# A change to a kernel

A Trainium2 kernel in Tile. Each change is traced through the code before it is run; then its result is given, and at the end why.

## The inputs

From the reference program:

~~~python
D_MODEL = 1024
BATCH = 1
SEQ = 128
DEPTH = 2
DEC_BATCH = 1
DEC_SEQ = 512
PAST_LEN = 128
GRID_W = 64
RET_HEADS = 8
RET_DK = 64
RET_DV = 64
RET_QK = RET_HEADS * RET_DK
RET_WIDTH = RET_HEADS * RET_DV
RET_CHUNK = 128
RET_DECAY_OFFSET = 5.0
MLA_HEADS = 8
MLA_NOPE = 64
MLA_ROPE = 32
MLA_V = 64
MLA_WIDTH = MLA_HEADS * MLA_V
Q_RANK = 256
KV_RANK = 128
D_MIX = RET_WIDTH + MLA_WIDTH
IN_COLS = 2 * RET_QK + 2 * RET_WIDTH + Q_RANK + KV_RANK + MLA_ROPE
D_FF = ((8 * D_MODEL // 3 + 255) // 256) * 256
N_MOD = 6
ROPE_BASE = 10000.0
ATTN_BLOCK = 128
EPS = 1e-6
kernel_name = 'hybrid_retention_mla_diffusion_step'
_drawn_inputs = setup_inputs
def setup_inputs(seed: int = 0) -> dict:
    key = jax.random.key(seed)
    keys = jax.random.split(key, 32)
    def nrm(i, shape, scale):
        return jax.random.normal(keys[i], shape, jnp.float32) * scale
    def gain(i, shape):
        return 1.0 + 0.05 * jax.random.normal(keys[i], shape, jnp.float32)
    decay_base = RET_DECAY_OFFSET + jnp.arange(RET_HEADS, dtype=jnp.float32)
    st_shape = (DEC_BATCH, DEPTH, RET_HEADS, RET_DK, RET_DV)
    return {
        'x_prompt': nrm(0, (BATCH, SEQ, D_MODEL), 1.0),
        'x_sample': nrm(1, (DEC_BATCH, DEC_SEQ, D_MODEL), 1.0),
        'cache_ckv': nrm(2, (DEC_BATCH, DEPTH, PAST_LEN, KV_RANK), 1.0),
        'cache_krope': nrm(3, (DEC_BATCH, DEPTH, PAST_LEN, MLA_ROPE), 1.0),
        'state_ret_fwd': nrm(4, st_shape, 0.5),
        'state_ret_bwd': nrm(5, st_shape, 0.5),
        'c': nrm(6, (DEC_BATCH, D_MODEL), 1.0),
        'c_ctx': nrm(7, (D_MODEL,), 1.0),
        'w_mod': nrm(8, (DEPTH, D_MODEL, N_MOD * D_MODEL), 0.5 * D_MODEL ** -0.5),
        'b_mod': nrm(9, (DEPTH, N_MOD * D_MODEL), 0.02),
        'g_norm_mix': gain(10, (DEPTH, D_MODEL)),
        'g_norm_ffn': gain(11, (DEPTH, D_MODEL)),
        'w_in': nrm(12, (DEPTH, D_MODEL, IN_COLS), D_MODEL ** -0.5),
        'g_q_a': gain(13, (DEPTH, Q_RANK)),
        'w_q_b': nrm(14, (DEPTH, Q_RANK, MLA_HEADS * (MLA_NOPE + MLA_ROPE)), Q_RANK ** -0.5),
        'g_kv_a': gain(15, (DEPTH, KV_RANK)),
        'w_kv_b': nrm(16, (DEPTH, KV_RANK, MLA_HEADS * (MLA_NOPE + MLA_V)), KV_RANK ** -0.5),
        'g_qn': gain(17, (DEPTH, MLA_NOPE)),
        'g_qr': gain(18, (DEPTH, MLA_ROPE)),
        'g_kn': gain(19, (DEPTH, MLA_NOPE)),
        'g_kr': gain(20, (DEPTH, MLA_ROPE)),
        'ret_p_fwd': decay_base + nrm(21, (DEPTH, RET_HEADS), 0.1),
        'ret_p_bwd': decay_base + nrm(22, (DEPTH, RET_HEADS), 0.1),
        'g_ret_gn': gain(23, (DEPTH, RET_WIDTH)),
        'b_ret_gn': nrm(24, (DEPTH, RET_WIDTH), 0.02),
        'w_o': nrm(25, (DEPTH, D_MIX, D_MODEL), D_MIX ** -0.5),
        'w_ffn_in': nrm(26, (DEPTH, D_MODEL, 2 * D_FF), D_MODEL ** -0.5),
        'w_ffn_out': nrm(27, (DEPTH, D_FF, D_MODEL), D_FF ** -0.5),
    }
def setup_inputs(seed=0):
    import zlib
    import numpy as np
    out = dict(_drawn_inputs(seed))
    spreads = {}
    factors = {'cache_ckv': 6.494,
     'cache_krope': 8.0,
     'state_ret_fwd': 3.18,
     'state_ret_bwd': 3.065,
     'g_norm_ffn': 2.885,
     'g_q_a': 8.0,
     'g_qn': 8.0,
     'g_qr': 8.0,
     'g_kn': 8.0,
     'g_ret_gn': 6.182,
     'b_ret_gn': 8.0}
    for name, (base, spread) in spreads.items():
        noise = np.random.default_rng([zlib.crc32(name.encode()), seed]).standard_normal(out[name].shape)
        drawn = base * np.exp(spread * noise) if base else spread * noise
        out[name] = __import__('jax').numpy.asarray(drawn.astype(out[name].dtype))
    for name, factor in factors.items():
        out[name] = (out[name] * factor).astype(out[name].dtype)
    return out
~~~

## The kernel

This version passes the check below. Parts that the changes do not touch are left out, as marked.

~~~python
from contextlib import ExitStack
import concourse.bass as bass
import concourse.tile as tile
from concourse import mybir
from concourse._compat import with_exitstack
F32 = mybir.dt.float32
F32R = mybir.dt.float32r
I32 = mybir.dt.int32
U32 = mybir.dt.uint32
AF = mybir.ActivationFunctionType
ALU = mybir.AluOpType
AX = mybir.AxisListType
P = 128
D = 1024
NL = 2
H = 8
NT = 5
TT = NT * P
KD = D // P
DFF = 2816
NFF = DFF // P
CHUNKS = ((0, 4), (4, 8), (8, 12), (12, 16), (16, 20), (20, 22))
EPS = 1e-6
# ... lines 24 to 29 stand in the diff
AHEAD = 6
FIRST_MOD = (((0, 128, 0),), ((128, 384, 0),), ((384, 512, 0), (512, 640, 1)))
RET = ("iigggiiigg",
       "riiririri",
       "ririririi")
PRO = "aiaiapaiippbibcpppbhbhch"
ATT = ("hcphpspsschpmcspcpmTssTTmnTTscsnn",
       "phhppstsptpstshvptstvTTnvTmsvTsmvnTnm",
       "pspptthhtpptssptvhsmvvvssvTTTnTTsnnmm",
       "thshvhtsststmvwTvtsvsvsTmTmTwT")
C_MIX, C_FFN, C_QA, C_KVA, C_RG, C_RB, C_QN, C_KN = 0, 8, 16, 18, 19, 23, 27, 28
def ffn_out_units(c0, c1):
# ... lines 42 to 50 stand in the diff
    for b in range(i, c1 - c0):
        o += [(1, b), (7, b - 1), (5, b), (3, b - 1), (6, b), (4, b - 1), (2, b)]
    return [(j, c0 + b) for j, b in o]
def stream():
# ... lines 55 to 62 stand in the diff
    for k in range(4):
        u.append(("in_low", k, 832))
    for r in range(4):
        u.append(("in_rg", r, 1024))
    for r in range(4):
        for k in range(4):
            u.append(("in_ret", (r, k), 768))
    for p in range(4):
        u.append(("kvq", p, 640))
    for q in range(4):
        for k in range(2):
            u.append(("w_o", (q, k), 1024))
    for c0, c1 in CHUNKS:
        for f in range(c0, c1):
            for g in range(2):
                u.append(("ffn_in", (f, g), 1024))
        for half in range(2):
            for k in ffn_out_units(c0, c1):
                u.append(("ffn_out", (half, k), 1024))
# ... lines 82 to 89 left out
):
    nc = tc.nc
    V, S, PE, GP = nc.vector, nc.scalar, nc.tensor, nc.gpsimd
# ... lines 93 to 102 left out
    def nm(s):
        cnt[0] += 1
        return f"{s}_{cnt[0]}"
    def big(shape, s, dt=F32):
        t = sl.tile([P, 1280], dt, tag="sl", name=nm(s))
        return view(t, shape)
# ... lines 109 to 127 left out
    def ps1(s):
        return p1.tile([P, 512], F32, tag="b1", name=nm(s))
    def ps2(s):
        return p2.tile([P, 1024], F32, tag="b2", name=nm(s))
# ... lines 132 to 142 left out
    S.activation(out=sc_e, in_=cond_t, func=AF.Exp, scale=-1.0)
    V.tensor_scalar(out=sc_e, in0=sc_e, scalar1=1.0, scalar2=None, op0=ALU.add)
    V.reciprocal(out=sc_e, in_=sc_e)
    V.tensor_tensor(out=sc_e, in0=sc_e, in1=cond_t, op=ALU.mult)
    scv = cp.tile([P, KD, 2, 16], F32, name="scv")
    V.tensor_copy(out=scv, in_=sc_e.unsqueeze(3).broadcast_to([P, KD, 2, 16]))
# ... lines 149 to 154 left out
    gt_d = [[dp.tile([2, D], F32, name=f"gt_d{l}_{i}") for i in range(2)] for l in range(NL)]
    def gemv_steps(l, g, wide=True, ahead=0):
        both = ps2("gemv") if wide else None
        acc = both[:, :512] if wide else ps1("gemv")
        raws = {}
        def load(k):
            for i in range(2):
                if wide:
                    raw = big([P, 1024], "wm")
# ... lines 164 to 167 left out
                raws[k, i] = raw
# ... lines 169 to 172 left out
        for k in range(KD):
            if k + ahead < KD:
                load(k + ahead)
            for j in range(4):
                PE.matmul(acc[32 * j:32 * j + 32, :], lhsT=scv[:, k].rearrange("p a b -> p (a b)"),
                          rhs=raws[k, j // 2][:, 512 * (j % 2):512 * (j % 2) + 512], start=(k == 0), stop=(k == KD - 1),
# ... lines 179 to 185 left out
        V.tensor_tensor(out=rows, in0=acc, in1=bm, op=ALU.add)
        tr = both[:, 512:] if wide else ps1("gemvT")
        for c in range(4):
            PE.transpose(tr[:, c * P:(c + 1) * P], rows[:, c * P:(c + 1) * P], ident)
# ... lines 190 to 200 left out
    def first_half(i, dst):
        both = ps2("gemv")
        acc, tr = both[:64, :512], both[:, 512:768]
        raws = []
        for k in range(KD):
            raw = big([P, 1024], "wm")
            nc.sync.dma_start(out=raw, in_=w_mod[0, k * P:(k + 1) * P, i * 1024:i * 1024 + 1024])
            raws.append(raw)
# ... lines 209 to 213 left out
        for k in range(KD):
            for j in range(2):
                PE.matmul(acc[32 * j:32 * j + 32, :], lhsT=scv[:, k].rearrange("p a b -> p (a b)"),
                          rhs=raws[k][:, 512 * j:512 * j + 512], start=(k == 0), stop=(k == KD - 1),
                          tile_position=(0, 32 * j))
        rows = slot([P, 512], "rows")
        V.tensor_tensor(out=rows[:64], in0=acc, in1=bm[:64], op=ALU.add)
        for c in range(4):
            PE.transpose(tr[:, c * 64:(c + 1) * 64], rows[:64, c * P:(c + 1) * P], ident[:64, :64])
        src = tr.rearrange("p (c j s r) -> p j c s r", c=4, j=2, s=2, r=16)
        V.tensor_copy(out=dst.rearrange("p (j c) s -> p j c s", j=2), in_=src[:, :, :, :, 0])
        yield
    def run(gen):
        for _ in gen:
# ... lines 228 to 230 left out
    for l in range(NL):
        off = 0
        for kind, args, w in weight_units():
            where[l, kind, args] = (off, w)
            off += P * w
        items += [(l, kind, args) for kind, args in stream()]
    state = {"load": 0, "next": 0}
    raws = {}
    sums = {}
    ready = []
    done = set()
# ... lines 242 to 249 stand in the diff
        raws[l, kind, args] = raw
    def load_item(l, kind, args):
# ... lines 252 to 277 stand in the diff
    def prefetch(n):
        while state["next"] < len(items):
            l, kind, args = items[state["next"]]
            if sum(cost(r[0]) for r in ready) + cost(kind) > n:
                break
            while state["load"] < min(len(items), state["next"] + (4 if kind == "prod" else 2)):
                load_item(*items[state["load"]])
                state["load"] += 1
            state["next"] += 1
            if kind == "prod":
                hi, lo = make_product(l, *args)
            else:
                raw = raws.pop((l, kind, args))
                w = where[l, kind, args][1]
                hi, lo = wgt("wh", F32R)[:, :w], wgt("wl", F32R)[:, :w]
                S.copy(out=hi, in_=raw)
                (nc.gpsimd if kind in ("kvq", "w_o") else V).tensor_tensor(out=lo, in0=raw, in1=f(hi), op=ALU.subtract)
            ready.append((kind, args, hi, lo))
    def take(n, kind, args=None):
        while len(ready) < n:
            prefetch(sum(cost(r[0]) for r in ready) + 2)
        got = [ready.pop(0) for _ in range(n)]
        for g in got:
            assert g[0] == kind, (g[0], kind)
            assert args is None or g[1] == args, (g[1], args)
        return [(g[2], g[3]) for g in got]
    def mm3(ps, a, b, first, last, more=False):
        (ah, al), (bh, bl) = a, b
        PE.matmul(ps, lhsT=ah, rhs=bh, start=first, stop=False, skip_group_check=more)
        PE.matmul(ps, lhsT=ah, rhs=bl, start=False, stop=False, skip_group_check=more)
        PE.matmul(ps, lhsT=al, rhs=bh, start=False, stop=last, skip_group_check=more)
    def rsqrt_of(v, w):
        y = small(w, "ry")
        a = small(w, "ra")
        V.tensor_scalar(out=y.bitcast(I32), in0=v.bitcast(I32), scalar1=-0.5, scalar2=1597463007.0,
                        op0=ALU.mult, op1=ALU.add)
        if w == 1:
            V.tensor_scalar(out=v, in0=v, scalar1=-0.5, scalar2=None, op0=ALU.mult)
            for _ in range(3):
# ... lines 317 to 319 left out
        for _ in range(3):
# ... lines 321 to 324 left out
    def rsqrt_act(v, w):
        y = small(w, "ry")
        a = small(w, "ra")
        S.activation(out=y, in_=v, func=AF.Ln)
        S.activation(out=y, in_=y, func=AF.Exp, scale=-0.5)
        V.scalar_tensor_tensor(out=a, in0=y, scalar=-0.5, in1=y, op0=ALU.mult, op1=ALU.mult)
        V.tensor_tensor(out=a, in0=a, in1=v, op=ALU.mult)
        V.scalar_tensor_tensor(out=y, in0=a, scalar=1.5, in1=y, op0=ALU.add, op1=ALU.mult)
# ... lines 333 to 335 left out
    xs_next = [[slot([P, 512], "x") for _ in range(2)] for _ in range(NT)]
    def load_x0():
        for t in ORDER:
            for h in range(2):
                c = slice(h * 512, (h + 1) * 512)
# ... lines 341 to 363 left out
    def log_gammas():
# ... lines 365 to 372 left out
        V.tensor_scalar(out=pc, in0=pr, scalar1=-100.0, scalar2=120.0, op0=ALU.max, op1=ALU.min)
        V.tensor_scalar(out=n_t, in0=pc, scalar1=magic, scalar2=None, op0=ALU.add)
        V.tensor_scalar(out=n_t, in0=n_t, scalar1=magic, scalar2=None, op0=ALU.subtract)
        V.tensor_tensor(out=f_t, in0=n_t, in1=pc, op=ALU.subtract)
        ln2 = 0.6931471805599453
        S.activation(out=w_t, in_=n_t, func=AF.Exp, scale=-ln2)
        V.tensor_scalar(out=w_t, in0=w_t, scalar1=1.0 + 2.0 ** -8, scalar2=None, op0=ALU.mult)
        V.tensor_scalar(out=w_t.bitcast(U32), in0=w_t.bitcast(U32), scalar1=0x7F800000, scalar2=None,
                        op0=ALU.bitwise_and)
# ... lines 382 to 384 left out
        V.tensor_scalar(out=e_t, in0=f_t, scalar1=coef[8], scalar2=None, op0=ALU.mult)
        for i in range(7, 0, -1):
            V.scalar_tensor_tensor(out=e_t, in0=e_t, scalar=coef[i], in1=f_t, op0=ALU.add, op1=ALU.mult)
        V.scalar_tensor_tensor(out=e_t, in0=e_t, scalar=1.0, in1=w_t, op0=ALU.add, op1=ALU.mult)
        om, es, s_t, s2 = tiny("lg_om"), tiny("lg_es"), tiny("lg_s"), tiny("lg_s2")
        V.tensor_scalar(out=om, in0=e_t, scalar1=-1.0, scalar2=1.0, op0=ALU.mult, op1=ALU.add)
        S.activation(out=LG, in_=om, func=AF.Ln)
        V.tensor_scalar(out=es, in0=e_t, scalar1=0.5, scalar2=None, op0=ALU.min)
        V.tensor_scalar(out=s_t, in0=es, scalar1=-1.0, scalar2=2.0, op0=ALU.mult, op1=ALU.add)
        V.reciprocal(out=s_t, in_=s_t)
        V.tensor_tensor(out=s_t, in0=s_t, in1=es, op=ALU.mult)
        V.tensor_tensor(out=s2, in0=s_t, in1=s_t, op=ALU.mult)
        at = tiny("lg_at")
        V.tensor_scalar(out=at, in0=s2, scalar1=1.0 / 17.0, scalar2=None, op0=ALU.mult)
        for i in (15, 13, 11, 9, 7, 5, 3):
            V.scalar_tensor_tensor(out=at, in0=at, scalar=1.0 / i, in1=s2, op0=ALU.add, op1=ALU.mult)
        V.scalar_tensor_tensor(out=at, in0=at, scalar=1.0, in1=s_t, op0=ALU.add, op1=ALU.mult)
        V.tensor_scalar(out=at, in0=at, scalar1=-2.0, scalar2=None, op0=ALU.mult)
        msk = tiny("lg_msk").bitcast(U32)
        V.tensor_scalar(out=msk, in0=e_t, scalar1=0.5, scalar2=None, op0=ALU.is_le)
        V.copy_predicated(out=LG, mask=msk, data=at)
# ... lines 406 to 409 left out
        S.activation(out=G128, in_=LGP, func=AF.Exp, scale=float(P))
    ST = [cp.tile([P, 4, 64], F32, name=f"st{d}") for d in range(2)]
    x_d = dp.tile([TT, D], F32, name="x_d")
    def x_src(l, t, h):
        c = slice(h * 512, (h + 1) * 512)
# ... lines 415 to 417 left out
    def tok(t):
        return slice(t * P, (t + 1) * P)
    def new_T():
        return [[big([P, 2, TT], n, F32R) for _ in range(4)] for n in ("Th", "Tl")]
    def Tk(T, k, c):
        return T[0][k // 2][:, k % 2, c], T[1][k // 2][:, k % 2, c]
    def inv_rms(xs):
        ms = small(2, "ms")
        for h in range(2):
            S.activation(out=junk, in_=xs[h], func=AF.Square, scale=1.0 / 32.0, accum_out=ms[:, h:h + 1])
        v = small(1, "v")
        V.scalar_tensor_tensor(out=v, in0=ms[:, 0:1], scalar=EPS, in1=ms[:, 1:2], op0=ALU.add, op1=ALU.add)
        return rsqrt_of(v, 1)
    def normed(xs, t, xn, r, wide=False):
        both = ps2("nT") if wide else None
        for h in range(2):
            V.tensor_scalar(out=xn[h], in0=xs[h], scalar1=r, scalar2=None, op0=ALU.mult)
            ps = both[:, h * 512:(h + 1) * 512] if wide else ps1("nT")
            for kk in range(4):
                PE.transpose(ps[:, kk * P:(kk + 1) * P], xn[h][:, kk * P:(kk + 1) * P], ident)
            yield h, ps.rearrange("p (a b) -> p a b", a=4)
    def norm_mod(xs, t, G, SH, shc, T, r):
        s = 1 if t == 4 else 0
        for h, ps in normed(xs, t, xs, r):
            tmp = slot([P, 4, P], "htmp")
            for kk in range(4):
# ... lines 444 to 447 left out
                else:
                    S.activation(out=tmp[:, kk], in_=ps[:, kk], func=AF.Identity,
                                 scale=G[:, k, s:s + 1], bias=SH[:, shc + k, s:s + 1])
            for j in range(2):
                th, tl = T[0][2 * h + j][:, :, tok(t)], T[1][2 * h + j][:, :, tok(t)]
                S.copy(out=th, in_=tmp[:, 2 * j:2 * j + 2])
                V.tensor_tensor(out=tl, in0=tmp[:, 2 * j:2 * j + 2], in1=f(th), op=ALU.subtract)
    def norm_quarters(xs, t, G, SH, shc, B):
        s = 1 if t == 4 else 0
        xn = [slot([P, 512], "xn") for _ in range(2)]
        cols = []
        for th in range(2):
            a, b = max(t * P, th * HT), min(t * P + P, th * HT + HT)
            if a < b:
                cols.append((th, slice(a - th * HT, b - th * HT), slice(a - t * P, b - t * P)))
        for h, ps in normed(xs, t, xn, inv_rms(xs), True):
            for kk in range(4):
                k = 4 * h + kk
                for th, dc, sc in cols:
                    if kk < 2:
                        V.tensor_scalar(out=B[h][th][:, kk, dc], in0=ps[:, kk, sc], scalar1=G[:, k, s:s + 1],
                                        scalar2=SH[:, shc + k, s:s + 1], op0=ALU.mult, op1=ALU.add)
                    else:
                        S.activation(out=B[h][th][:, kk, dc], in_=ps[:, kk, sc], func=AF.Identity,
                                     scale=G[:, k, s:s + 1], bias=SH[:, shc + k, s:s + 1])
    def first_norm(xs, X):
        for t in ORDER:
            for h, ps in normed(xs[t], t, xs[t], inv_rms(xs[t])):
                S.copy(out=X[2 * h][:, :, tok(t)], in_=ps[:, 0:2])
                V.tensor_copy(out=X[2 * h + 1][:, :, tok(t)], in_=ps[:, 2:4])
    def first_scale(X, G):
        for j in range(4):
            for kk in range(2):
                k = 2 * j + kk
                for a, b, s in ((0, 512, 0), (512, 640, 1)):
                    x = X[j][:, kk, a:b]
                    if kk == 0:
                        V.tensor_scalar(out=x, in0=x, scalar1=G[:, k, s:s + 1], scalar2=None, op0=ALU.mult)
                    else:
                        S.activation(out=x, in_=x, func=AF.Copy, scale=G[:, k, s:s + 1])
    def first_shift(X, SH, T):
        for g in FIRST_MOD:
            for j in range(4):
                for kk in range(2):
                    k = 2 * j + kk
                    for a, b, s in g:
                        x, sh = X[j][:, kk, a:b], SH[:, k, s:s + 1]
                        hi, lo = T[0][j][:, kk, a:b], T[1][j][:, kk, a:b]
                        S.activation(out=hi, in_=x, func=AF.Identity, bias=sh)
                        V.scalar_tensor_tensor(out=lo, in0=x, scalar=sh, in1=f(hi), op0=ALU.add, op1=ALU.subtract)
    def gain(l, g_col, sc_chunk, name):
        G = lp.tile([P, KD, 2], F32, tag=name, name=nm(name))
        V.scalar_tensor_tensor(out=G, in0=modT[l][:, sc_chunk:sc_chunk + KD, :], scalar=1.0,
                               in1=gc_t[:, l, g_col:g_col + KD].unsqueeze(2).broadcast_to([P, KD, 2]),
                               op0=ALU.add, op1=ALU.mult)
# ... lines 503 to 532 left out
    for l in range(NL):
        mT = modT[l]
        gl = gc_t[:, l]
        if l == 0:
# ... lines 537 to 539 left out
            scale, shift = first_half(1, mT[:, 8:16]), first_half(0, mT[:, 0:8])
# ... lines 541 to 557 left out
        def in_tok_mm(ws, t, w, ps):
            assert (l, "T", t) in done
            n = KD // len(ws)
            for k in range(KD):
                wh, wl = ws[k // n]
# ... lines 563 to 656 left out
        V.scalar_tensor_tensor(out=GQK, in0=gl[:, C_QN:C_QN + 1], scalar=96.0 ** -0.5, in1=gl[:, C_KN:C_KN + 1],
                               op0=ALU.mult, op1=ALU.mult)
# ... lines 659 to 668 left out
        V.tensor_copy(out=cosg[:, 1, :, 1], in_=cosg[:, 1, :, 0])
        ident8 = slot([P, P], "ident8")
        V.tensor_scalar(out=ident8, in0=ident, scalar1=0.125, scalar2=None, op0=ALU.mult)
# ... lines 672 to 691 left out
        V.tensor_scalar(out=KDt, in0=KDt, scalar1=0.125, scalar2=None, op0=ALU.mult)
# ... lines 693 to 696 left out
        S.copy(out=cc_[:, 0], in_=craw)
        V.tensor_tensor(out=cc_[:, 1], in0=craw, in1=f(cc_[:, 0]), op=ALU.subtract)
# ... lines 699 to 702 left out
        V.tensor_reduce(out=sm0, in_=S0, axis=AX.X, op=ALU.add)
        V.tensor_scalar(out=sm0, in0=sm0, scalar1=-1.0 / 64.0, scalar2=None, op0=ALU.mult)
        V.tensor_tensor(out=S0, in0=S0, in1=sm0.unsqueeze(2).broadcast_to([P, 8, 64]), op=ALU.add)
# ... lines 706 to 715 left out
        def in_ret_steps(r):
            ws = take(4, "in_ret")
# ... lines 718 to 766 left out
        def ret_steps(u):
# ... lines 768 to 773 left out
            both = ps2("rT")
# ... lines 775 to 802 left out
            both = ps2("rS")
# ... lines 804 to 814 left out
            if u < 4:
                qd = []
                for d in range(2):
                    q_ = slot([P, 4, P], "qd")
                    GP.tensor_tensor(out=q_, in0=qT.rearrange("p (c n) -> p c n", c=4),
# ... lines 820 to 822 left out
            ov = ps1("ov")
            for i in range(4):
                c = slice(i * P, (i + 1) * P)
                for a in range(2):
                    PE.matmul(ov[64 * a:64 * a + 64, c], lhsT=blk(2, i)[:, 64 * a:64 * a + 64], rhs=sps[a][:, i],
                              start=True, stop=(u == 4), tile_position=(0, 64 * a))
                if u < 4:
                    for d in range(2):
                        for a in range(2):
                            rows = slice(64 * a, 64 * a + 64)
                            PE.matmul(ov[rows, c], lhsT=ST[d][rows, i], rhs=qd[d][rows, i], start=False, stop=(d == 1),
                                      tile_position=(64 * a, 64 * a))
            yield 2.8
            if u < 4:
                cat[u] = big([P, 2, TT], "cat", F32R)
            group_norm(ov, u)
            yield 0.9
        def final_state_steps():
            for d in range(2):
                vd = slot([P, 512], "vdp")
                decayed(vd, PV, d, 0, H)
                U = ps1("UP")[:, :256].rearrange("p (r e) -> p r e", r=4)
                for r in range(4):
                    for a in range(2):
                        c = slice(r * P + 64 * a, r * P + 64 * a + 64)
                        PE.matmul(U[64 * a:64 * a + 64, r], lhsT=PK[:, c], rhs=vd[:, c], start=True, stop=True,
                                  tile_position=(0, 64 * a))
                so = slot([P, 4, 64], "so")
                S.copy(out=so, in_=U)
# ... lines 852 to 856 left out
        def pair_steps(p):
            (wh, wl), = take(1, "kvq")
            KH = big([P, 6, 2, 96], "KH")
# ... lines 860 to 863 left out
            for g in range(3):
                ps = ps1("kvb")
                for j in range(2):
# ... lines 867 to 872 left out
                    mm3(ps[:, 256 * j:256 * j + 256], a, (wh[:, :256], wl[:, :256]), True, True)
                kv = ps.rearrange("p (t a e) -> p t a e", t=2, a=2)
                S.copy(out=KH[:, 2 * g:2 * g + 2, :, 0:64], in_=kv[:, :, :, 0:64])
                S.copy(out=VS[:, 2 * g:2 * g + 2], in_=kv[:, :, :, 64:128])
                S.activation(out=jk[:, 4 * g:4 * g + 4], in_=ps.rearrange("p (a e) -> p a e", a=4)[:, :, 0:64],
                             func=AF.Square, scale=0.125)
                yield 0.7
            v = small(32, "kv")
            V.tensor_reduce(out=v[:, 0:12], in_=jk, axis=AX.X, op=ALU.add)
# ... lines 882 to 887 left out
            for t0, n in ((0, 2), (2, 2), (4, 1)):
                ps = ps1("qb")[:, :192 * n]
                for j in range(n):
                    for k in range(2):
                        c = slice(256 + 192 * k, 448 + 192 * k)
                        mm3(ps[:, 192 * j:192 * j + 192], (qa[k][:, 0, tok(t0 + j)], qa[k][:, 1, tok(t0 + j)]),
                            (wh[:, c], wl[:, c]), k == 0, k == 1)
                S.copy(out=QH[:, t0:t0 + n].rearrange("p a b c -> p (a b c)"), in_=ps)
                S.activation(out=jq[:, 2 * t0:2 * t0 + 2 * n], in_=ps.rearrange("p (a e) -> p a e", e=96),
                             func=AF.Square, scale=0.125)
# ... lines 898 to 900 left out
            V.tensor_reduce(out=v[:, 12:22], in_=jq[:, :, 0:64], axis=AX.X, op=ALU.add)
            V.tensor_reduce(out=v[:, 22:32], in_=jq[:, :, 64:96], axis=AX.X, op=ALU.add)
# ... lines 903 to 921 left out
            if p < 3:
                prefetch(2)
            yield 0.1
        KT, QTh, PKQ = {}, {}, {}
        def head_steps(h):
            p, a = h // 2, h % 2
            KH, QH = KHs[p], QHs[p]
            kq = big([P, 2, TT], "kT", F32R)
            ps = ps1("kT")[:96]
            for i in range(4):
                PE.transpose(ps[:, i * P:(i + 1) * P], KH[:, i, a], ident)
            S.copy(out=kq[:96, 0, :512], in_=ps)
            V.tensor_tensor(out=kq[:96, 1, :512], in0=ps, in1=f(kq[:96, 0, :512]), op=ALU.subtract)
            yield 0.45
            ps = ps1("qT")[:96]
            for i in range(4):
                PE.transpose(ps[:, i * P:(i + 1) * P], QH[:, i, a], ident)
            qh, ql = slot([P, 512], "qh", F32R), slot([P, 512], "ql", F32R)
            S.activation(out=qh[:96], in_=ps, func=AF.Copy, scale=GQK[:96])
            V.scalar_tensor_tensor(out=ql[:96], in0=ps, scalar=GQK[:96], in1=f(qh[:96]),
                                   op0=ALU.mult, op1=ALU.subtract)
            yield 0.45
            ps = ps1("kTc")[:96]
            for i, src in enumerate((KH[:, 4, a], KH[:, 5, a], QH[:, 4, a])):
                PE.transpose(ps[:, i * P:(i + 1) * P], src, ident)
            S.copy(out=kq[:96, 0, 512:], in_=ps[:, 0:P])
            V.tensor_tensor(out=kq[:96, 1, 512:], in0=ps[:, 0:P], in1=f(kq[:96, 0, 512:]), op=ALU.subtract)
            if a == 0:
                PKQ[p] = slot([P, 2, 2, P], "pkq")
            S.copy(out=PKQ[p][:96, a, 0], in_=ps[:, P:2 * P])
            S.activation(out=PKQ[p][:96, a, 1], in_=ps[:, 2 * P:3 * P], func=AF.Copy, scale=GQK[:96])
# ... lines 953 to 955 left out
        def softmax_steps(h):
            kq, (qh, ql) = KT[h], QTh[h]
            Ps[h] = [None] * 2
            for t in range(4):
                ps = ps2("S")
                for n in range(2):
                    ks = slice(n * 320, n * 320 + 320)
                    mm3(ps[:, 192 + 320 * n:512 + 320 * n], (qh[:96, tok(t)], ql[:96, tok(t)]),
# ... lines 964 to 966 left out
                V.tensor_reduce(out=nm_, in_=s, axis=AX.X, op=ALU.max, negate=True)
                if t % 2 == 0:
                    Ps[h][t // 2] = big([P, 2, TT], "P")
# ... lines 970 to 973 left out
                GP.tensor_tensor(out=p, in0=p, in1=sm.broadcast_to([P, TT]), op=ALU.mult)
# ... lines 975 to 979 left out
        def pt_steps(h):
            assert all((l, "P", h, t) in done for t in range(4))
            PTs[h] = []
            for kt in range(5):
                pt = ps1("PT")
                for t in range(4):
                    PE.transpose(pt[:, t * P:(t + 1) * P], Ps[h][t // 2][:, t % 2, kt * P:(kt + 1) * P], ident)
                sb = slot([P, 512], "PTs")
                S.copy(out=sb, in_=pt)
                PTs[h].append(sb)
                yield 0.45
        def pv_steps(p):
            o = ps1("po")
            for kt in range(5):
                for a in range(2):
                    PE.matmul(o[64 * a:64 * a + 64, :], lhsT=value(p, kt, a), rhs=PTs[2 * p + a][kt],
# ... lines 996 to 998 left out
            split(cat[4 + p], slice(0, 512), o)
            yield 0.9
        def prompt_steps(p):
            assert 2 * p + 1 in KT
            cat[4 + p] = big([P, 2, TT], "cat", F32R)
            ps = ps1("Sp")[:, :256]
            for a in range(2):
                PE.matmul(ps[:, a * P:(a + 1) * P], lhsT=PKQ[p][:96, a, 1], rhs=PKQ[p][:96, a, 0], start=True, stop=True)
            nm_ = small(2, "nmax")
            V.tensor_reduce(out=nm_, in_=ps.rearrange("p (h k) -> p h k", h=2), axis=AX.X, op=ALU.max, negate=True)
# ... lines 1009 to 1016 left out
            pt = ps1("PTp")[:, :256]
            for a in range(2):
                PE.transpose(pt[:, a * P:(a + 1) * P], pp[:, a], ident)
            sb = slot([P, 256], "PTps")
            S.copy(out=sb, in_=pt)
            o = ps1("pop")[:, :P]
            for a in range(2):
                PE.matmul(o[64 * a:64 * a + 64, :], lhsT=value(p, 5, a), rhs=sb[:, a * P:(a + 1) * P],
                          start=True, stop=True, tile_position=(0, 64 * a))
            split(cat[4 + p], slice(512, 640), o)
# ... lines 1027 to 1033 left out
        def w_o_steps():
            for n in range(1, 4):
                prefetch(2 * n)
# ... lines 1037 to 1041 left out
                  n=head_steps(2 * p + 2) if p < 3 else none, t=pt_old, T=pt_steps(2 * p), v=pv_old,
                  m=prompt_steps(p), c=tail, w=w_o_steps() if p == 3 else none)
            pt_old, pv_old = pt_steps(2 * p + 1), pv_steps(p)
        run(pt_old)
        run(pv_old)
        xs = [None] * NT
        gtb = {}
        def apply_gate(ps, t, cs):
            s = 1 if t == 4 else 0
            h = cs.start // 512
            c = slice(cs.start - 512 * h, cs.stop - 512 * h)
# ... lines 1053 to 1064 stand in the diff
            xs[t] = []
            for h in range(2):
                x = slot([P, 512], "x")
                nc.sync.dma_start(out=x, in_=x_src(l, t, h))
                xs[t].append(x)
        for q in range(2):
            ws = take(2, "w_o")
            prefetch(LOOK)
            for t in ORDER:
                wo_mm(ws, q, t)
        G2 = gain(l, C_FFN, 32, "G2")
        ws = take(4, "w_o")
        B = [[big([P, 4, HT], "B") for _ in range(2)] for _ in range(2)]
        M = {j: [big([P, 4, HT], n, F32R) for n in ("Mh", "Ml")] for j in (1, 2)}
        def operand(j, src, c, neg=False):
            hi, lo = M[j][0][:, :, c], M[j][1][:, :, c]
            if neg:
                S.activation(out=hi, in_=src, func=AF.Copy, scale=-1.0)
                V.scalar_tensor_tensor(out=lo, in0=src, scalar=-1.0, in1=f(hi), op0=ALU.mult, op1=ALU.subtract)
# ... lines 1084 to 1160 stand in the diff
        seen = {fb: set() for fb in range(NFF)}
# ... lines 1162 to 1175 stand in the diff
            ks = ffn_out_units(c0, c1)
            for half in range(2):
                if half == 0:
                    p = ps1("fo"), ps1("fo"), ps1("fo"), ps2("fo")
                    accs = [p[0], p[1], p[2], p[3][:, :512], p[3][:, 512:]]
                else:
                    p = ps2("fo"), ps1("fo"), ps1("fo"), ps1("fo")
                    accs = [p[0][:, :512], p[0][:, 512:], p[1], p[2], p[3]]
                last = ci == len(CHUNKS) - 1 and half == 1
                for k0 in ks:
                    (wh, wl), = take(1, "ffn_out")
                    prefetch(6)
                    order = [(t, kk) for kk in range(2) for t in range(NT)]
                    if last:
                        order = [(t, kk) for t in range(NT) for kk in range(2)]
                    for n, (t, kk) in enumerate(order):
                        k = k0 + kk
                        mm3(accs[t], (act[k][:, 0, tok(t)], act[k][:, 1, tok(t)]),
                            (wh[:, kk * 512:kk * 512 + 512], wl[:, kk * 512:kk * 512 + 512]), k == c0, k == c1 - 1)
                        if k == c1 - 1:
                            apply_gate(accs[t], t, slice(half * 512, half * 512 + 512))
                            if ci == len(CHUNKS) - 1:
                                c = slice(half * 512, half * 512 + 512)
                                if l < NL - 1:
                                    dst = x_d[tok(t), c]
# ... lines 1201 to 1208 stand in the diff
            if l + 1 < NL and ci == GEMV_CHUNK:
                gemv = gemv_steps(l + 1, 0, wide=False, ahead=1)
                next(gemv)
            for n, _ in enumerate(first if ci == 0 else in_steps(ci)):
                if gemv is not None and n >= 2 and n % 3 == 0:
                    next(gemv, None)
            if gemv is not None:
                run(gemv)
            out_steps(ci)
        xs_next = xs
_OUTS = [((1, 128, 1024), 'float32'), ((1, 512, 1024), 'float32'), ((1, 2, 128, 128), 'float32'),
         ((1, 2, 128, 32), 'float32'), ((1, 2, 8, 64, 64), 'float32'), ((1, 2, 8, 64, 64), 'float32')]
def _layout(inp):
# ... lines 1222 to 1240 left out
    for l in range(NL):
# ... lines 1242 to 1244 left out
        for kind, g, w in weight_units():
            if kind == "in_low":
                u = kmaj(w_in[g * 256:(g + 1) * 256, 2048:2464], 2)
            elif kind == "in_rg":
                u = kmaj(w_in[:, 1536 + g * P:1536 + (g + 1) * P], 8)
            elif kind == "in_ret":
# ... lines 1251 to 1253 left out
            elif kind == "kvq":
                u = np.concatenate([a["w_kv_b"][l][:, g * 256:(g + 1) * 256],
                                    kmaj(a["w_q_b"][l][:, g * 192:(g + 1) * 192], 2)], axis=1)
            elif kind == "w_o":
                q, k = g
                u = kmaj(w_o[k * 512:(k + 1) * 512, q * 256:(q + 1) * 256], 4)
            elif kind == "ffn_in":
                fb, i = g
                u = kmaj(w_fi[:, DFF * i + fb * P:DFF * i + (fb + 1) * P], 8)
            else:
                half, k = g
                u = kmaj(w_fo[k * P:(k + 2) * P, half * 512:(half + 1) * 512], 2)
            assert u.shape == (P, w), (kind, u.shape)
# ... lines 1267 to 1298 left out
def kernel(**inputs):
# ... lines 1300 to 1306 left out
    args = []
    for name, a in arrays.items():
        args.append(nc.dram_tensor(name, a.shape, _mybir.dt.from_np(a.dtype), kind="ExternalInput").ap())
    for i, (shape, dtype) in enumerate(_OUTS):
        dt = _mybir.dt.from_np(_np.dtype(dtype))
        ap = nc.dram_tensor(f"out_{i}_dram", shape, dt, kind="ExternalOutput").ap()
        args.append(ap[0] if i < 2 else ap)
    with _tile.TileContext(nc) as tc:
        tile_hybrid_step(tc, *args)
    r = _run(nc, [arrays], core_ids=[0])
    return tuple(r.results[0][f"out_{i}_dram"] for i in range(len(_OUTS)))
~~~

## The check

Each version is built for the chip and then run in the instruction-level simulator with its race detector on. The run must end, and the outputs must be finite and agree with the reference within bounds. A version can fail by a data race, a semaphore race, a deadlock, NaN or inf, wrong values, a read of memory that it has not written, or a refusal by the build. The simulator fills memory that was never written with NaN and refuses most reads of bytes that still belong to an earlier tile. Tile gives a tile its slot at its first write; tiles of one tag take their slots in the order in which the code first writes them, while other ready work may be reordered; a deadlock over slots is found when the kernel is built. The race detector takes semaphore waits and drains, with what follows from them, as order. Queue order serves between TensorE's matmuls and transposes, except in the row-tile case below; on another engine it does not order a compute instruction's write after an earlier compute instruction's read, whatever the distance. It also counts as data races, when nothing orders them, two engines on one PSUM bank and 32-partition quadrant, reads included; two matmuls from different row tiles of one tiling mode into one bank and quadrant; and two Pool instructions in which different Q7 cores both read or both write the same 16 partitions, the cores being counted from each operand's start partition. A wait on an engine's compute instruction covers its earlier compute instructions. Most reads of SBUF or PSUM bytes last written under another tensor's name are refused, padding included.

## Change 1, to the kernel above

~~~diff
--- before.py
+++ after.py
@@ -24,6 +24,7 @@
 NGC = 29
 LOOK = 4
 HT = TT // 2
+LEAD = 4
 GEMV_CHUNK = 1
 FRONT = ("lgllbglgblgrbgbgrnrbGgngrnfGGgGrrGGrGGrG",
          "gnnnglnflglblbnrlrbGGggGbrrgrGggGGrbrgGr")
@@ -42,9 +43,10 @@
     return list(range(c0, c1, 2))
 def product_order(c0, c1, first):
     if first:
-        o = [(1, 0), (2, 0), (1, 1), (2, 1), (5, 0), (5, 1), (6, 0), (6, 1), (7, 0), (7, 1), (3, 0), (3, 1), (4, 0),
-             (1, 2), (4, 1), (5, 2), (2, 2), (6, 2)]
-        i = 3
+        o = [(j, b) for b in range(4) for j in (1, 2)]
+        o += [(5, 0), (5, 1), (6, 0), (6, 1), (7, 0), (7, 1), (3, 0), (3, 1), (4, 0), (5, 2), (4, 1), (5, 3), (6, 2),
+              (6, 3), (7, 2), (7, 3), (3, 2), (4, 2)]
+        i = c1
     else:
         o = [(1, 0), (5, 0), (2, 0), (6, 0), (1, 1), (5, 1), (7, 0), (3, 0), (6, 1), (4, 0), (2, 1)]
         i = 2
@@ -55,8 +57,11 @@
     out = [(kind, args) for kind, args, _ in weight_units() if not kind.startswith("ffn")]
     for ci, (c0, c1) in enumerate(CHUNKS):
         fo = [("ffn_out", (half, k)) for half in range(2) for k in ffn_out_units(c0, c1)]
-        out += [("prod", p) for p in product_order(c0, c1, ci == 0) + [(3, c1 - 1), (7, c1 - 1)]]
-        out += fo[:1] + [("prod", (4, c1 - 1))] + fo[1:]
+        out += [("prod", p) for p in product_order(c0, c1, ci == 0)]
+        if ci == 0:
+            out += [("prod", (j, c1 - 1)) for j in (3, 4)] + fo
+        else:
+            out += [("prod", (j, c1 - 1)) for j in (3, 7)] + fo[:1] + [("prod", (4, c1 - 1))] + fo[1:]
     return out
 def weight_units():
     u = []
@@ -242,8 +247,6 @@
     def cost(kind):
         return 1 if kind == "prod" else 2
     def load_piece(l, kind, args):
-        if (l, kind, args) in raws:
-            return
         off, w = where[l, kind, args]
         raw = wgt("raw")[:, :w]
         nc.sync.dma_start(out=raw, in_=wts[l, off:off + P * w].rearrange("(p f) -> p f", p=P))
@@ -252,26 +255,33 @@
         if kind != "prod":
             load_piece(l, kind, args)
         elif args[0] == 1:
+            for u in range(1 if args[1] < LEAD else 2):
+                load_piece(l, "ffn_in", (args[1], u))
+        elif args[0] == 5 and args[1] < LEAD:
             for u in range(2):
                 load_piece(l, "ffn_in", (args[1], u))
     def make_product(l, j, fb):
-        u0, u1 = raws[l, "ffn_in", (fb, 0)], raws[l, "ffn_in", (fb, 1)]
-        a11, a12, a21, a22 = u0[:, :512], u0[:, 512:], u1[:, :512], u1[:, 512:]
+        u0, u1 = raws[l, "ffn_in", (fb, 0)], raws.get((l, "ffn_in", (fb, 1)))
+        a11, a12 = u0[:, :512], u0[:, 512:]
+        a21, a22 = (None, None) if u1 is None else (u1[:, :512], u1[:, 512:])
+        E = GP if fb < LEAD else V
         if j == 5:
             sums[fb, 1] = slot([P, 512], "S1")
-            V.tensor_tensor(out=sums[fb, 1], in0=a21, in1=a22, op=ALU.add)
+            E.tensor_tensor(out=sums[fb, 1], in0=a21, in1=a22, op=ALU.add)
         elif j == 6:
             sums[fb, 2] = slot([P, 512], "S2")
-            V.tensor_tensor(out=sums[fb, 2], in0=sums[fb, 1], in1=a11, op=ALU.add)
+            E.tensor_tensor(out=sums[fb, 2], in0=sums[fb, 1], in1=a11, op=ALU.add)
         elif j == 7:
-            V.tensor_tensor(out=a21, in0=a21, in1=a11, op=ALU.add)
+            E.tensor_tensor(out=a21, in0=a21, in1=a11, op=ALU.add)
         elif j == 3:
-            V.tensor_tensor(out=a12, in0=a12, in1=sums[fb, 2], op=ALU.add)
+            E.tensor_tensor(out=a12, in0=a12, in1=sums[fb, 2], op=ALU.add)
         src = {1: a11, 2: a12, 3: a12, 4: a22, 5: sums.get((fb, 1)), 6: sums.get((fb, 2)), 7: a21}[j]
         t = wgt("wprod", F32R)
         hi, lo = t[:, :512], t[:, 512:]
         S.copy(out=hi, in_=src)
         V.tensor_tensor(out=lo, in0=src, in1=f(hi), op=ALU.subtract)
+        if j == 2 and fb < LEAD:
+            del raws[l, "ffn_in", (fb, 0)]
         if j == 4:
             del raws[l, "ffn_in", (fb, 0)], raws[l, "ffn_in", (fb, 1)]
         return hi, lo
@@ -1053,12 +1063,14 @@
             tmp = slot([P, 512], "yt")[:, :cs.stop - cs.start]
             V.tensor_tensor(out=tmp, in0=ps, in1=gtb["g"][2 * s + h][:, c], op=ALU.mult)
             V.tensor_tensor(out=xs[t][h][:, c], in0=xs[t][h][:, c], in1=tmp, op=ALU.add)
-        def wo_mm(ws, q, t):
-            ps = ps1("wo")[:, :256]
+        def wo_acc(ps, ws, t):
             for k in range(KD):
                 wh, wl = ws[k // 4]
                 c = slice((k % 4) * 256, (k % 4 + 1) * 256)
                 mm3(ps, (cat[k][:, 0, tok(t)], cat[k][:, 1, tok(t)]), (wh[:, c], wl[:, c]), k == 0, k == KD - 1)
+        def wo_mm(ws, q, t):
+            ps = ps1("wo")[:, :256]
+            wo_acc(ps, ws, t)
             apply_gate(ps, t, slice(q * 256, (q + 1) * 256))
         gtb["g"] = load_gt(l, 0)
         for t in range(NT):
@@ -1084,77 +1096,96 @@
             else:
                 S.copy(out=hi, in_=src)
                 V.tensor_tensor(out=lo, in0=src, in1=f(hi), op=ALU.subtract)
-        def late_operands():
-            for j in (5, 6, 7, 3, 4):
+        def combine(j, c):
+            if j not in M:
                 M[j] = [big([P, 4, HT], n, F32R) for n in ("Mh", "Ml")]
-            for j in (5, 6, 7, 3, 4):
-                for c in (slice(0, 192), slice(192, HT)):
-                    (b11, b12), (b21, b22) = [[B[i][n][:, :, c] for n in range(2)] for i in range(2)]
-                    if j == 5:
-                        V.tensor_tensor(out=b11, in0=b12, in1=b11, op=ALU.subtract)
-                    elif j == 6:
-                        V.tensor_tensor(out=b11, in0=b22, in1=b11, op=ALU.subtract)
-                    elif j == 7:
-                        V.tensor_tensor(out=b12, in0=b12, in1=b22, op=ALU.subtract)
-                    elif j == 4:
-                        V.tensor_tensor(out=b21, in0=b21, in1=b11, op=ALU.subtract)
-                    operand(j, {5: b11, 6: b11, 7: b12, 3: b22, 4: b21}[j], c, j == 3)
+            (b11, b12), (b21, b22) = [[B[i][n][:, :, c] for n in range(2)] for i in range(2)]
+            if j == 5:
+                V.tensor_tensor(out=b11, in0=b12, in1=b11, op=ALU.subtract)
+            elif j == 6:
+                V.tensor_tensor(out=b11, in0=b22, in1=b11, op=ALU.subtract)
+            elif j == 7:
+                V.tensor_tensor(out=b12, in0=b12, in1=b22, op=ALU.subtract)
+            elif j == 4:
+                V.tensor_tensor(out=b21, in0=b21, in1=b11, op=ALU.subtract)
+            operand(j, {5: b11, 6: b11, 7: b12, 3: b22, 4: b21}[j], c, j == 3)
+        EARLY, LATE = slice(0, 192), slice(192, HT)
+        def wo_part(t, q):
+            ps = ps1("wo")[:, :256]
+            wo_acc(ps, ws[2 * (q - 2):2 * (q - 2) + 2], t)
+            return ps
         for i, t in enumerate(ORDER):
-            for q in range(2):
-                wo_mm(ws[2 * q:2 * q + 2], 2 + q, t)
+            pss = [wo_part(t, q) for q in (2, 3)]
+            if i == 3:
+                operand(1, B[0][0], slice(0, HT), True)
+                operand(2, B[1][0], slice(0, HT), True)
             if i > 0:
                 norm_quarters(xs[ORDER[i - 1]], ORDER[i - 1], G2, mT, 24, B)
-            if i == 3:
-                operand(1, B[0][0], slice(0, HT), True)
-                operand(2, B[1][0], slice(0, HT))
+            for q in (2, 3):
+                apply_gate(pss[q - 2], t, slice(q * 256, (q + 1) * 256))
             if i == 2:
                 prefetch(LOOK)
         blocks = {}
-        def product(j, fb, act, lead):
+        def product(j, fb, act):
             (wh, wl), = take(1, "prod", (j, fb))
-            prefetch(6)
+            lead = fb < LEAD
+            if not (lead and j < 3):
+                prefetch(6)
             if fb not in blocks:
-                if lead:
-                    blocks[fb] = [ps1("A")[:, :HT], None, None, big([P, 1280], "fe")]
-                else:
+                blocks[fb] = {"e": big([P, 1280], "fe")}
+                if not lead:
                     ab = ps2("AB")
-                    blocks[fb] = [ab[:, :HT], ab[:, 512:512 + HT], None, big([P, 1280], "fe")]
+                    blocks[fb].update(A=ab[:, :HT], B=ab[:, 512:512 + HT])
             bl = blocks[fb]
-            if j == 2 and lead:
-                bl[1] = ps1("B")[:, :HT]
+            if lead and j == 1:
+                bl["X"] = ps1("X")[:, :HT]
             if j == 5:
                 if not lead:
-                    bl[2] = ps1("D")[:, :HT]
-                elif fb == 0:
-                    both = ps2("D")
-                    bl[2] = both[:, :HT]
-                    blocks[1][2] = both[:, 512:512 + HT]
-            A, Bk, Dk, e = bl
-            ps = {2: Bk, 5: Dk, 3: Dk}.get(j, A)
-            for k in range(4):
-                kc = slice(k * P, (k + 1) * P)
-                mm3(ps, (wh[:, kc], wl[:, kc]), (M[j][0][:, k], M[j][1][:, k]), k == 0 and j in (1, 2, 5), k == 3,
-                    j not in (1, 2, 5))
-            e1, e2, u = e[:, :HT], e[:, HT:TT], e[:, TT:TT + HT]
+                    bl["D"] = ps1("D")[:, :HT]
+                elif fb < 2:
+                    ab = ps2("AD")
+                    bl.update(A=ab[:, :HT], D=ab[:, 512:512 + HT])
+                else:
+                    bl.update(A=ps1("A")[:, :HT], D=ps1("D")[:, :HT])
+            e = bl["e"]
+            bank = {5: "D", 3: "D", 1: "A", 2: "B"}.get(j, "A")
+            if lead and j < 3:
+                bank = "X"
+            ps = bl[bank]
+            new = bank not in seen[fb]
+            seen[fb].update((bank, j))
+            for n in range(3):
+                for k in range(4):
+                    kc = slice(k * P, (k + 1) * P)
+                    PE.matmul(ps, lhsT=(wl if n == 1 else wh)[:, kc], rhs=M[j][n == 2][:, k], start=new and n + k == 0,
+                              stop=n == 2 and k == 3, skip_group_check=not new)
+            e1, e2, u, s1 = e[:, :HT], e[:, HT:TT], e[:, TT:TT + HT], e[:, TT + HT:]
             if j == 1:
-                S.copy(out=e1, in_=A)
+                S.copy(out=s1 if lead else e1, in_=ps)
             elif j == 2:
-                V.tensor_tensor(out=e1, in0=e1, in1=Bk, op=ALU.subtract)
-            elif j == 5:
-                S.copy(out=u, in_=Dk)
-            elif j == 6:
-                S.copy(out=e2, in_=A)
+                if lead:
+                    S.activation(out=e1, in_=ps, func=AF.Silu, scale=-1.0)
+                else:
+                    V.tensor_tensor(out=e1, in0=e1, in1=ps, op=ALU.add)
+            elif j in (5, 6):
+                d = u if j == 5 else e2
+                if lead:
+                    V.tensor_tensor(out=d, in0=s1, in1=ps, op=ALU.add)
+                else:
+                    S.copy(out=d, in_=ps)
             elif j == 7:
-                V.tensor_tensor(out=u, in0=u, in1=A, op=ALU.add)
+                V.tensor_tensor(out=u, in0=u, in1=ps, op=ALU.add)
             elif j == 3:
-                V.tensor_tensor(out=e2, in0=e2, in1=Dk, op=ALU.add)
-                S.activation(out=e[:, :TT], in_=e[:, :TT], func=AF.Silu, scale=-1.0)
-            seen[fb].add(j)
+                V.tensor_tensor(out=e2, in0=e2, in1=ps, op=ALU.add)
+                c = slice(HT if lead else 0, TT)
+                S.activation(out=e[:, c], in_=e[:, c], func=AF.Silu, scale=-1.0)
             if j in (3, 7) and {3, 7} <= seen[fb]:
                 assert {1, 2, 5, 6} <= seen[fb]
                 V.tensor_tensor(out=e2, in0=e2, in1=u, op=ALU.mult)
             if j == 4:
-                V.tensor_tensor(out=e1, in0=e1, in1=A, op=ALU.mult)
+                if lead:
+                    V.tensor_tensor(out=s1, in0=s1, in1=ps, op=ALU.add)
+                V.tensor_tensor(out=e1, in0=e1, in1=s1 if lead else ps, op=ALU.mult)
                 act[fb] = big([P, 2, TT], "act", F32R)
                 split(act[fb], slice(0, TT), e[:, :TT])
                 del blocks[fb]
@@ -1162,14 +1193,26 @@
         acts = [{} for _ in CHUNKS]
         def in_steps(ci):
             c0, c1 = CHUNKS[ci]
-            for j, fb in product_order(c0, c1, ci == 0) + [(3, c1 - 1), (7, c1 - 1)]:
-                product(j, fb, acts[ci], fb < 2)
+            for j, fb in product_order(c0, c1, ci == 0) + [(3, c1 - 1), (4 if ci == 0 else 7, c1 - 1)]:
+                product(j, fb, acts[ci])
                 yield
         first = in_steps(0)
-        for _ in range(4):
+        combine(5, EARLY)
+        prefetch(LOOK)
+        for _ in range(5):
             next(first)
+            prefetch(4)
         norm_quarters(xs[ORDER[-1]], ORDER[-1], G2, mT, 24, B)
-        late_operands()
+        combine(5, LATE)
+        for _ in range(3):
+            next(first)
+            prefetch(5)
+        prefetch(6)
+        for j in (6, 7, 3, 4):
+            for c in (EARLY, LATE):
+                combine(j, c)
+            next(first)
+            next(first)
         def out_steps(ci):
             c0, c1 = CHUNKS[ci]
             act = acts[ci]
@@ -1201,8 +1244,8 @@
                                 else:
                                     dst = y_prompt[:, c] if t == 4 else y_sample[tok(t), c]
                                 nc.sync.dma_start(out=dst, in_=xs[t][half])
-                        if half == 0 and k0 == c0 and n == (2 if c1 - c0 == 2 else 1):
-                            product(4, c1 - 1, act, False)
+                        if ci > 0 and half == 0 and k0 == c0 and n == (2 if c1 - c0 == 2 else 1):
+                            product(4, c1 - 1, act)
         gtb["g"] = load_gt(l, 1)
         for ci in range(len(CHUNKS)):
             gemv = None
~~~

### Trace

1. The diff, hunk by hunk.
 - `LEAD = 4` is a new constant.
 - `product_order` for the first chunk becomes (1,b),(2,b) for b=0..3, then 5,6,7,3,4 interleaved; `i = c1` makes its loop empty.
 - `stream` orders chunk 0 as products, then (3,3),(4,3), then all `ffn_out`.
 - `load_piece` loses its early return. `load_item` loads u0 alone for j=1 with fb<4, and both pieces again at j=5. Tile name `raw`.
 - `make_product` runs the sums on GpSimd for fb<4 and drops u0 after j=2.
 - `wo_mm` is split into `wo_acc` plus the gate.
 - `late_operands` becomes `combine(j, c)`. In the ORDER loop, `wo_part` fills two `b1` tiles, operands 1 and 2 move above `norm_quarters`, and operand 2 is negated.
 - `product` gains banks X, A, B, D, a new matmul loop and new sums in the slices of `fe`.
 - `in_steps` and the lead-in change order. `out_steps` runs the late product 4 only for ci>0.

2. Order of chunk 0. The list is 8 items of j=1,2, then 18 items, (5,0) through (4,2), then (3,3),(4,3). For each of b=0..3 the items 1,2,5,6,7,3,4 occur once: b=3 has (5,3),(6,3),(7,3) in the list and (3,3),(4,3) appended. `in_steps(0)` appends `(3, c1 - 1), (4 ...)`, the same pair as `stream`. `take` asserts on order and meets equal lists. Closed.

3. Weight pieces. Is a released piece still read? At (1,0), u0 is loaded and u1 is None through `raws.get`. (2,0) reads a12 = u0[:, 512:] and deletes u0. (5,0) loads both again under fresh tiles; j=7 then alters the new a21 and j=3 the new a12, after j=2 used the old, unaltered a12. Could load-ahead replace u0 before (2,b)? The loader runs at most 4 items past `next`; the item (5,0) is six items after (2,0) (index 8 against 1), and (5,3) is far beyond (2,3), index 7. (2,3) at index 7 against (5,0) at index 8 concerns another fb. Closed for names. The slot count of `raw` is in a left-out line.

4. GpSimd legality. `E.tensor_tensor` takes `raw` and `S1`/`S2`, which are SBUF, with outputs in SBUF and all starting at partition 0. The Trainium skill's GPSIMD page gives core k partitions 16k to 16k+15 for every instruction, so consecutive adds keep each core on its own partitions. No PSUM operand occurs. Closed.

5. Algebra of the lead blocks. X: j=1 starts the bank, `new` true; S copies P1 to s1 = e[:, 960:1280], 320 columns, inside 1280. j=2 finds "X" in `seen`, so start is False and the bank holds P1+P2, with operand 2 negated; Silu(-X) goes to e1. j=5: u = s1+P5. j=6: A starts fresh, e2 = s1+P6. j=7: u += P6+P7. j=3: D = P5+P3, so e2 = P1+P6+P5+P3. j=4: s1 += P6+P7+P4, and e1 is multiplied by it. These equal the former sums with A = P1+P6+P7+P4. Non-lead blocks use e1 = P1+P2, matching the new sign. The three matmul terms are wh·Mhi, wl·Mhi, wh·Mlo, as in `mm3`. Closed.

6. PSUM starts. `ps2("AD")` is 4 KiB, with A in its first 2 KiB bank and D in its second, so one start does not clear the other's bits. X is one `b1` tile, read by ScalarE before j=2 writes it; Tile orders that pair. Closed.

7. The ORDER loop. Who writes the columns that `operand(1, B[0][0], slice(0, HT), True)` reads? HT = 640 // 2 = 320. `norm_quarters` for tile t writes B[h][th] over a = max(128t, 320th) to b = min(128t+128, 320th+320). For th=0: t=0 gives 0:128, t=1 gives 128:256, t=2 gives a=256, b=320, so columns 256:320. Tiles 3 and 4 write nothing there. Columns 0:320 of B[0][0] and B[1][0] thus need three token tiles, 0, 1 and 2.

8. Run the loop by hand.
 - i=0: `wo_part`, no norm, gates.
 - i=1: norm of ORDER[0].
 - i=2: norm of ORDER[1].
 - i=3: `if i == 3:` comes first, with `operand(1, ...)` and `operand(2, ...)` over 0:320; only after it does `if i > 0:` run norm of ORDER[2].
 Before the change the norm of ORDER[2] stood above the operands, so three tiles were written; now two are. ORDER itself is on a left-out line, but no two tiles cover 0:320, whatever the order.

9. Could something else have filled the missing columns? B is made by `big([P, 4, HT], "B")`, a new `sl` tile for this layer, just before the loop. Its only printed writers are `norm_quarters` and the in-place `combine`, whose first call is after the loop. Could scheduling put the later norm first? Dependencies follow the order of the code: a read issued before a write makes the write wait for the read. The read therefore sees bytes either never written or written under a former tile of the `sl` slot. With the first three of ORDER being 0, 1, 2 in some order, as the former code needed, at least 64 columns of each of the four kk rows are missing.

10. Does the read truly take them? `operand` with neg runs `S.activation(out=hi, in_=src, func=AF.Copy, scale=-1.0)` over `src` whole, c = 0:320. Every partition and all four kk rows are read. This is the finding, in layer 0 already.

11. Remaining places. `combine(5, EARLY)` reads columns 0:192 of B[0][0] and B[0][1]. It follows the loop, where ORDER[0..3] are normed; with the last tile being t=4, th=1 columns 0:192 come from tiles 2 and 3. It holds. `combine(5, LATE)` follows the last norm. In `combine`, j=6 reads the b11 left by j=5, as before. Four `fe` tiles may be live instead of about two beside B (4) and M (14); the `sl` count is left out, so no total can be formed. Two `wo` tiles live per trip fit the `b1` use of at least three shown by `out_steps`.

12. Weighing. The unwritten read of step 8 is met on every schedule, in the first layer, and is a read of bytes no writer of B has yet produced. A slot deadlock at build remains only a possibility resting on unseen counts. The forecast is that the simulator refuses the operand read, or meets unwritten memory there.

Verdict before the run: it reads memory that it has not written, or goes out of bounds (chance of passing: 3 in 100).

### Result

The version read memory that it had not written, or went out of bounds.

~~~text
RuntimeError: Attempt to read data for sbuf tensor B_819_4443 (id: 624) accessed memory that's potentially conflicting with
  - P_606_3454 (line 112, id: 484)
~~~

## Trying a fix

Steps 8 to 10 found this: B_819_4443 is a `B` tile read by `operand` before the third norm, and P_606_3454 is the earlier softmax tile whose bytes step 9 expected. The repair puts both operands below `norm_quarters`, so every column has its writer.

~~~diff
--- before.py
+++ after.py
@@ -1117,9 +1117,9 @@
         for i, t in enumerate(ORDER):
             pss = [wo_part(t, q) for q in (2, 3)]
+            if i > 0:
+                norm_quarters(xs[ORDER[i - 1]], ORDER[i - 1], G2, mT, 24, B)
             if i == 3:
                 operand(1, B[0][0], slice(0, HT), True)
                 operand(2, B[1][0], slice(0, HT), True)
-            if i > 0:
-                norm_quarters(xs[ORDER[i - 1]], ORDER[i - 1], G2, mT, 24, B)
             for q in (2, 3):
                 apply_gate(pss[q - 2], t, slice(q * 256, (q + 1) * 256))
~~~

At i == 3 the norms of ORDER[0] to ORDER[2] now precede both operands, as in the passing version, so columns 0:320 of `B[0][0]` and `B[1][0]` are written. The two `wo` tiles stay live across the norm exactly as the change wanted, and no tile is added. A slot shortage in `sl` or `raw` would already have stopped the build, which got as far as simulation. A race or wrong value behind the first fault is the remaining risk. Chance of passing: 91 in 100.

The patched version passed the check.

The run confirms that the operands now read columns already written; it was not made on a chip. The patch cures the fault, adds no more order than needed, and gives up only the place of the two operands above the norm; the split `wo` tiles stay. That columns 0:320 are then written rests on the left-out ORDER. The other hunks passed together, so none is proven alone.

## Why change 1 failed

The deciding rule is the check's own: most reads of bytes that still belong to an earlier tile are refused, the reads in `operand` among them. Before the change, the third norm stood above the two `operand` calls, and Tile's order of read after write then protected them.

On a chip (not run) the operands would take stale bytes of earlier tiles into products 1 and 2, so the results would be wrong there too.

The trace in hindsight. Step 8 decided it, with steps 7, 9 and 10 for the columns, the earlier tile and the whole read. Step 3 is false where it says "(5,0) is six items after (2,0) (index 8 against 1)": 8 - 1 is seven. Its closing is unharmed, since the loader takes indices only up to `next` + 3. Steps 3 and 11 left the `raw` and `sl` slot counts open. The patched version keeps the other hunks and passed, so no slot deadlock was found; step 11's doubt about `fe` space is settled for the build.

To carry over. When a reader of a tile filled piece by piece in a loop is moved past one of the fills, count which columns have been written on that trip and compare them with the whole slice that is read.
